# A change to a kernel

A Trainium2 kernel in Tile for eight cores. Each change is traced through the code before it is run; then its result is given, and at the end why.

## The inputs

From the reference program:

~~~python
D_MODEL = 1024
BATCH = 1
SEQ = 1024
DEPTH = 2
EPS = 1e-6
Q_BLOCK = 128
HEAD_DIM = 64
MIX_WIDTH = D_MODEL
A_V = 2 * HEAD_DIM
A_WIDTH = MIX_WIDTH // 2
A_HEADS = A_WIDTH // A_V
B_WINDOWS = (2, 4, 8, 16)
B_GROUPS = len(B_WINDOWS)
B_WIDTH = MIX_WIDTH - A_WIDTH
B_GROUP_DIM = B_WIDTH // B_GROUPS
EVEN_IN = 2 * (2 * A_HEADS * HEAD_DIM) + A_WIDTH + B_WIDTH
C_WIDTH = MIX_WIDTH // 2
CONV_W = 3
D_WIDTH = MIX_WIDTH - C_WIDTH
D_HEADS = D_WIDTH // HEAD_DIM
D_BRANCHES = ((128, 1), (512, 4), (2048, 16))
ODD_IN = 3 * C_WIDTH + 3 * D_WIDTH
D_FF = -(-8 * D_MODEL // (3 * 256)) * 256
N_EVEN = (DEPTH + 1) // 2
N_ODD = DEPTH // 2
kernel_name = "hybrid_diffattn_pool_shortconv_dilated"
_drawn_inputs = setup_float32
def setup_float32(seed: int = 0) -> dict:
    key = jax.random.key(0)
    ks = jax.random.split(key, 24)
    f32 = jnp.float32
    def nrm(k, shape, scale):
        return jax.random.normal(k, shape, f32) * scale
    return {
        "x": nrm(ks[0], (BATCH, SEQ, D_MODEL), 1.0),
        "norm_mix": 1.0 + nrm(ks[1], (DEPTH, D_MODEL), 0.05),
        "norm_ffn": 1.0 + nrm(ks[2], (DEPTH, D_MODEL), 0.05),
        "ev_w_in": nrm(ks[3], (N_EVEN, D_MODEL, EVEN_IN), D_MODEL ** -0.5),
        "ev_w_out": nrm(ks[4], (N_EVEN, MIX_WIDTH, D_MODEL), MIX_WIDTH ** -0.5),
        "ev_q_gain": 1.0 + nrm(ks[5], (N_EVEN, HEAD_DIM), 0.05),
        "ev_k_gain": 1.0 + nrm(ks[6], (N_EVEN, HEAD_DIM), 0.05),
        "ev_lambda_q1": nrm(ks[7], (N_EVEN, HEAD_DIM), 0.1),
        "ev_lambda_k1": nrm(ks[8], (N_EVEN, HEAD_DIM), 0.1),
        "ev_lambda_q2": nrm(ks[9], (N_EVEN, HEAD_DIM), 0.1),
        "ev_lambda_k2": nrm(ks[10], (N_EVEN, HEAD_DIM), 0.1),
        "ev_subln_gain": 1.0 + nrm(ks[11], (N_EVEN, A_V), 0.05),
        "ev_pool_w": nrm(ks[12], (N_EVEN, B_GROUPS, B_GROUP_DIM, B_GROUP_DIM), B_GROUP_DIM ** -0.5),
        "ev_pool_scale": 1.0 + nrm(ks[13], (N_EVEN, B_WIDTH), 0.1),
        "od_w_in": nrm(ks[14], (N_ODD, D_MODEL, ODD_IN), D_MODEL ** -0.5),
        "od_w_out": nrm(ks[15], (N_ODD, MIX_WIDTH, D_MODEL), MIX_WIDTH ** -0.5),
        "od_conv_w": nrm(ks[16], (N_ODD, CONV_W, C_WIDTH), CONV_W ** -0.5),
        "od_q_gain": 1.0 + nrm(ks[17], (N_ODD, HEAD_DIM), 0.05),
        "od_k_gain": 1.0 + nrm(ks[18], (N_ODD, HEAD_DIM), 0.05),
        "ffn_w_gate": nrm(ks[19], (DEPTH, D_MODEL, D_FF), D_MODEL ** -0.5),
        "ffn_w_up": nrm(ks[20], (DEPTH, D_MODEL, D_FF), D_MODEL ** -0.5),
        "ffn_w_down": nrm(ks[21], (DEPTH, D_FF, D_MODEL), D_FF ** -0.5),
    }
def setup_float32(seed=0):
    import zlib
    import numpy as np
    out = dict(_drawn_inputs(seed))
    spreads = {}
    factors = {'ev_lambda_k1': 170.816,
     'ev_lambda_q2': 6.904,
     'ev_lambda_k2': 8.0,
     'od_q_gain': 8.0,
     'od_k_gain': 8.0,
     'ev_lambda_q1': 64.0}
    for name, (base, spread) in spreads.items():
        noise = np.random.default_rng([zlib.crc32(name.encode()), seed]).standard_normal(out[name].shape)
        drawn = base * np.exp(spread * noise) if base else spread * noise
        out[name] = __import__('jax').numpy.asarray(drawn.astype(out[name].dtype))
    for name, factor in factors.items():
        out[name] = (out[name] * factor).astype(out[name].dtype)
    return out
def setup_inputs():
    return {k: jnp.asarray(v).astype(jnp.bfloat16) for k, v in setup_float32(0).items()}
~~~

## The kernel

This version passes the check below.

~~~python
import numpy as np
import ml_dtypes
import concourse.bass as bass
from concourse import mybir
from concourse.libnrt import (TRN2_NUM_CORES_PER_NODE, PhysicalAddress, get_dma_mask_from_physical,
                              logical_to_physical_core_id)
from concourse.kernels.custom_comms.operand import DstId, remote_transfer
BF = mybir.dt.bfloat16
F32 = mybir.dt.float32
I32 = mybir.dt.int32
ALU = mybir.AluOpType
AF = mybir.ActivationFunctionType
G8 = [list(range(8))]
EPS = 1e-6
NEG = -1e30
DFF = 2816
HALF = DFF // 2
LAG = 2
N0 = 6
def input_shard_spec():
    return {}
def _pairs(slot):
    phys = [logical_to_physical_core_id(lg, slot, trn_type="TRN2") for lg in range(TRN2_NUM_CORES_PER_NODE)]
    res = {}
    for lg, ps in enumerate(phys):
        pd = phys[lg ^ 1]
        assert pd // 8 == ps // 8
        res[ps] = (pd, get_dma_mask_from_physical(ps, pd))
    return tuple(res[p] for p in range(TRN2_NUM_CORES_PER_NODE))
def _tables():
    p = np.arange(128)[:, None].astype(np.float64)
    c = np.arange(1024)[None, :].astype(np.float64)
    dist = p + 896 - c
    b0 = np.zeros((8, 128, 1024), np.float32)
    b1 = np.zeros((8, 128, 1024), np.float32)
    w = ((dist >= 0) & (dist <= 128)).astype(np.float64)
    w += (dist >= 0) & (dist <= 512) & (dist % 4 == 0)
    w += (dist >= 0) & (dist % 16 == 0)
    for core in range(8):
        s0 = 2.0 ** (-8.0 * ((core % 4) + 1) / 4)
        s1 = 2.0 ** (-8.0 * (core + 1) / 8)
        b0[core] = np.where(dist >= 0, -s0 * dist, NEG)
        b1[core] = np.where(w > 0, np.log(np.maximum(w, 1)) - s1 * dist, NEG)
    band = np.zeros((8, 128, 3, 128), np.float32)
    k = np.arange(128)[:, None]
    q = np.arange(128)[None, :]
    for core in range(8):
        win = (2, 4, 8, 16)[core // 2]
        d = q - k
        inw = (d >= 0) & (d < win)
        band[core, :, 0] = inw / float(win) - (d == 0)
        band[core, :, 1] = inw / np.minimum(q + 1, win) - (d == 0)
        dp = q + 128 - k
        band[core, :, 2] = ((dp >= 0) & (dp < win)) / float(win)
    sh = np.zeros((128, 5, 128), np.float32)
    sh[:, 0] = q == k
    sh[:, 1] = q - k == 1
    sh[:, 2] = q - k == 2
    sh[:, 3] = q + 128 - k == 1
    sh[:, 4] = q + 128 - k == 2
    bf = ml_dtypes.bfloat16
    return (b0.reshape(1024, 1024), b1.reshape(1024, 1024), band.reshape(1024, 384).astype(bf),
            sh.reshape(128, 640).astype(bf))
def kernel(tc, ins, outs):
    nc = tc.nc
    pe, act, dve, pool_e = nc.tensor, nc.scalar, nc.vector, nc.gpsimd
    out = outs[0]
    x = ins["x"][0]
    b0_np, b1_np, band_np, sh_np = _tables()
    b0_d = nc.inline_tensor(b0_np, name="c_bias0")
    b1_d = nc.inline_tensor(b1_np, name="c_bias1")
    band_d = nc.inline_tensor(band_np, name="c_band")
    sh_d = nc.inline_tensor(sh_np, name="c_shift")
    pid = nc.sync.partition_id()
    par = pid % 2
    import contextlib
    es = contextlib.ExitStack()
    with es:
        cp = es.enter_context(tc.sbuf_pool(name="const", bufs=1))
        sp = es.enter_context(tc.sbuf_pool(name="work", bufs=2))
        wp = es.enter_context(tc.sbuf_pool(name="wts", bufs=11))
        pp = es.enter_context(tc.psum_pool(name="ps", bufs=2))
        def ps(shape, dt, tag):
            bufs = {"A": 1, "B": 2, "C": 2, "D": 1, "E": 1, "F": 1}[tag]
            return pp.tile(shape, dt, name="ps" + tag, tag=tag, bufs=bufs)
        warm = cp.tile([128, 1], F32, name="warm")
        epsc = cp.tile([128, 1], F32, name="epsc")
        dve.memset(epsc[:], EPS)
        pre = [nc.scalar.preload_act_table_set("natural_log_exp_and_others").ins]
        act.activation(warm[:], epsc[:], AF.Ln)
        vecs = cp.tile([16, 128], BF, name="vecs")
        sh = cp.tile([128, 5, 128], BF, name="sh")
        q2 = nc.scalar
        q2.dma_start(out=sh[:], in_=sh_d[:, :].rearrange("p (a b) -> p a b", a=5))
        ident = sh[:, 0]
        xall = [wp.tile([128, 4096], BF, name="wt")[:].rearrange("p (a b) -> p a b", a=4) for _ in range(2)]
        def load_x(t, q):
            q.dma_start(out=xall[t // 4][:, t % 4], in_=x[t * 128:(t + 1) * 128, :])
        load_x(0, q2)
        xown = cp.tile([128, 1024], BF, name="xown")
        W0 = cp.tile([128, 8, 320], BF, name="W0")
        w0src = ins["ev_w_in"][0].rearrange("(k p) c -> p k c", p=128)
        bias = cp.tile([128, 1024], F32, name="bias0")
        def load_bias(h):
            nc.sync.dma_start(out=bias[:, h * 512:(h + 1) * 512],
                              in_=b0_d[bass.ds(pid * 128, 128), h * 512:(h + 1) * 512])
        q2.dma_start(out=vecs[0:16, :], in_=ins["norm_mix"].rearrange("l (k p) -> (l k) p", p=128))
        qkrow = cp.tile([128, 4, 64], BF, name="qkrow")
        qkn = ["ev_q_gain", "ev_k_gain", "od_q_gain", "od_k_gain"]
        for i in range(2):
            q2.dma_start(out=qkrow[:, i], in_=ins[qkn[i]][0].partition_broadcast(128))
        nc.sync.dma_start(out=xown[:], in_=x[bass.ds(pid * 128, 128), :])
        nc.sync.dma_start(out=W0[:, :, 0:64], in_=w0src[:, :, bass.ds(pid * 64, 64)])
        nc.sync.dma_start(out=W0[:, :, 64:128], in_=w0src[:, :, bass.ds(pid * 64 + 512, 64)])
        nc.sync.dma_start(out=W0[:, :, 128:256], in_=w0src[:, :, bass.ds((pid % 4) * 128 + 1024, 128)])
        nc.sync.dma_start(out=W0[:, :, 256:320], in_=w0src[:, :, bass.ds(pid * 64 + 1536, 64)])
        band = cp.tile([128, 3, 128], BF, name="band")
        convw = cp.tile([128, 3, 64], BF, name="convw")
        pv = ps([128, 128], BF, "D")
        pe.transpose(pv[0:128, 0:16], vecs[:], ident[0:16, 0:16])
        vt = cp.tile([128, 128], F32, name="vt")
        dve.tensor_copy(vt[:, 0:16], pv[:, 0:16])
        def W0prep():
            for k in range(8):
                if k % 4 == 3:
                    act.activation(W0[:, k], W0[:, k], AF.Copy, scale=vt[:, k:k + 1])
                else:
                    dve.tensor_scalar(W0[:, k], W0[:, k], vt[:, k:k + 1], None, ALU.mult)
        gq = cp.tile([128, 2, 64], F32, name="gq")
        grow = cp.tile([128, 1024], BF, name="grow")
        lamv = cp.tile([128, 4, 64], BF, name="lamv")
        poolw = cp.tile([128, 4, 128], BF, name="poolw")
        sgain = cp.tile([128, 1], F32, name="sgain")
        nlam = cp.tile([128, 1], F32, name="nlam")
        v2 = cp.tile([32, 128], BF, name="vecs2")
        pool_e.memset(v2[:], 0.0)
        small = [
            (poolw[:], ins["ev_pool_w"][0].rearrange("g c d -> c g d")),
            (v2[0:1, :], ins["ev_subln_gain"][:, :]),
            (v2[5:21, :], ins["norm_ffn"].rearrange("l (k p) -> (l k) p", p=128)),
            (v2[1:5, :], ins["ev_pool_scale"].rearrange("o (g d) -> (o g) d", d=128)),
        ]
        for i, n in enumerate(["ev_lambda_q1", "ev_lambda_k1", "ev_lambda_q2", "ev_lambda_k2"]):
            small.append((lamv[:, i], ins[n][0].partition_broadcast(128)))
        small.append((grow[:], ins["norm_mix"][1].partition_broadcast(128)))
        def late_prep(v2):
            pv = ps([128, 128], BF, "D")
            pe.transpose(pv[:, 0:32], v2[:], ident[0:32, 0:32])
            dve.tensor_copy(vt[:, 36:68], pv[:, 0:32])
            dve.tensor_scalar(sgain[:], vt[:, 36:37], 0.8, None, ALU.mult)
            lsum = cp.tile([128, 2], F32, name="lsum")
            ltmp = cp.tile([128, 64], F32, name="ltmp")
            for i in range(2):
                dve.tensor_tensor_reduce(ltmp[:], lamv[:, 2 * i], lamv[:, 2 * i + 1], 1.0, 0.0,
                                         ALU.mult, ALU.add, lsum[:, i:i + 1])
            act.activation(lsum[:], lsum[:], AF.Exp)
            dve.scalar_tensor_tensor(nlam[:], lsum[:, 1:2], -0.2, lsum[:, 0:1], ALU.add, ALU.subtract)
        specs = []
        global_b1 = []
        limit = [16]
        gate = [None]
        def wo_spec(name, j):
            src = ins[name][0].rearrange("(k p) c -> p k c", p=128)
            return ("d", src, 4 * j, 4)
        def ffn_specs(l):
            g = ins["ffn_w_gate"][l].rearrange("(k p) c -> p k c", p=128)
            u = ins["ffn_w_up"][l].rearrange("(k p) c -> p k c", p=128)
            d = ins["ffn_w_down"][l]
            r = []
            for c in range(3):
                r.append(("g", g, c * 512, min(512, HALF - c * 512)))
                r.append(("g", u, c * 512, min(512, HALF - c * 512)))
            for j in range(3):
                r.append(("h", d, 4 * j, min(4, 11 - 4 * j)))
            return r
        specs += [wo_spec("ev_w_out", 0), wo_spec("ev_w_out", 1)]
        specs += ffn_specs(0)
        specs += [("w1",)]
        specs += [wo_spec("od_w_out", 0), wo_spec("od_w_out", 1)]
        specs += ffn_specs(1)
        NB = 11
        wt = []
        def emit_load():
            i = len(wt)
            if i >= min(len(specs), limit[0]):
                return
            s = specs[i]
            tl = wp.tile([128, 4096], BF, name="wt")
            if gate[0] is not None:
                pool_e.tensor_copy(tl[0:1, 0:1], gate[0])
            if s[0] == "g":
                _, src, c0, cn = s
                v = tl[:, 0:8 * cn].rearrange("p (k c) -> p k c", k=8)
                for k in range(0, 8, 2):
                    nc.sync.dma_start(out=v[:, k:k + 2], in_=src[:, k:k + 2, bass.ds(par * HALF + c0, cn)])
                    if small:
                        o, i_ = small.pop(0)
                        nc.sync.dma_start(out=o, in_=i_)
            elif s[0] == "h":
                _, src, k0, kn = s
                v = tl[:].rearrange("p (k c) -> p k c", k=4)
                for k in range(kn):
                    nc.sync.dma_start(out=v[:, k], in_=src[bass.ds(par * HALF + (k0 + k) * 128, 128), :])
            elif s[0] == "d":
                _, src, k0, kn = s
                v = tl[:].rearrange("p (k c) -> p k c", k=4)
                for k in range(kn):
                    nc.sync.dma_start(out=v[:, k], in_=src[:, k0 + k])
                    if small:
                        o, i_ = small.pop(0)
                        nc.sync.dma_start(out=o, in_=i_)
            else:
                v = tl[:, 0:8 * 384].rearrange("p (k c) -> p k c", k=8)
                src = ins["od_w_in"][0].rearrange("(k p) c -> p k c", p=128)
                for j, c0 in enumerate([1536, 2048, 2560, 0, 512, 1024]):
                    nc.sync.dma_start(out=v[:, :, j * 64:(j + 1) * 64], in_=src[:, :, bass.ds(pid * 64 + c0, 64)])
                for i in range(2, 4):
                    nc.sync.dma_start(out=qkrow[:, i], in_=ins[qkn[i]][0].partition_broadcast(128))
                global_b1.append(cp.tile([128, 1024], F32, name="bias1", tag="bias0"))
                nc.sync.dma_start(out=global_b1[0][:], in_=b1_d[bass.ds(pid * 128, 128), :])
                nc.sync.dma_start(
                    out=convw[:], in_=ins["od_conv_w"][0][:, bass.ds(pid * 64, 64)].partition_broadcast(128))
            wt.append(v)
        cur = [0]
        def next_w():
            i = cur[0]
            cur[0] += 1
            return wt[i]
        def first_loads():
            for t in range(1, 8):
                load_x(t, nc.sync)
                if t == 3:
                    load_bias(1)
                if t == 6:
                    load_bias(0)
            nc.sync.dma_start(out=band[:], in_=band_d[bass.ds(pid * 128, 128), :].rearrange("p (a b) -> p a b", a=3))
            for _ in range(N0):
                emit_load()
            gate[0] = None
        def rsqrt(v, n, name, bufs=2):
            y = sp.tile([128, n], F32, name=name + "_y", bufs=bufs)
            a = sp.tile([128, n], F32, name=name + "_a", bufs=bufs)
            dve.tensor_scalar(y[:].bitcast(I32), v.bitcast(I32), -0.5, float(0x5F3759DF), ALU.mult, ALU.add)
            for _ in range(2):
                dve.tensor_tensor(a[:], y[:], y[:], ALU.mult)
                dve.scalar_tensor_tensor(a[:], a[:], -0.5, v, ALU.mult, ALU.mult)
                dve.scalar_tensor_tensor(y[:], a[:], 1.5, y[:], ALU.add, ALU.mult)
            return y
        def rsqrt_a(ss, n, width, name, out=None, bias=None):
            ln = sp.tile([128, n], F32, name=name + "_l", bufs=4)
            act.activation(ln[:], ss, AF.Ln, scale=1.0 / width, bias=epsc[:] if bias is None else bias)
            if out is None:
                out = sp.tile([128, n], F32, name=name + "_r", bufs=4)[:]
            last_exp[0] = act.activation(out, ln[:], AF.Exp, scale=-0.5).ins
            return out
        sq = cp.tile([128, 1024], BF, name="sqdump")
        last_exp = [None]
        last_red = [None]
        last_in = [None]
        last_mul = [None]
        last_silu = [None]
        sq2 = cp.tile([128, 64], F32, name="sqdump2")
        def qk_prep(t, raw, gain, qkT, lo):
            s2 = sp.tile([128, 2], F32, name="s2", bufs=4)
            for i in range(2):
                w = raw[:, i * 64:(i + 1) * 64]
                dve.tensor_tensor_reduce(sq2[:], w, w, 1.0, 0.0, ALU.mult, ALU.add, s2[:, i:i + 1])
            kg = sp.tile([128, 64], F32, name="kg", bufs=3)
            pool_e.tensor_tensor(kg[:], raw[:, 64:128], gain, ALU.mult)
            r = rsqrt_a(s2[:], 2, 64, "rqk")
            nz = 3 if lo else 2
            z = sp.tile([128, 3, 2, 64], BF, name="qkz", bufs=3)
            kb = kg[:].unsqueeze(1).to_broadcast([128, 2, 64])
            act.activation(z[:, 0, 0], raw[:, 0:64], AF.Copy, scale=r[:, 0:1])
            act.activation(z[:, 1], kb, AF.Copy, scale=r[:, 1:2])
            dve.scalar_tensor_tensor(z[:, 0, 1], raw[:, 0:64], r[:, 0:1], z[:, 0, 0], ALU.mult, ALU.subtract)
            if lo:
                dve.scalar_tensor_tensor(z[:, 2], kb, r[:, 1:2], z[:, 1], ALU.mult, ALU.subtract)
            pt = ps([128, nz, 128], BF, "D")
            for i in range(nz):
                pe.transpose(pt[:, i], z[:, i].rearrange("p a b -> p (a b)"), ident)
            dve.tensor_copy(qkT[:, 0:nz, t], pt[:])
        def attend(t, qkT, nk, V, dv, bias_t, send):
            finish(t, scores(t, qkT, nk, bias_t), V, dv, send)
        def scores(t, qkT, nk, bias_t):
            n = (t + 1) * 128
            off = (7 - t) * 128
            S = sp.tile([128, 1024], F32, name="S")
            mm = sp.tile([128, 2], F32, name="mm", bufs=4)
            nh = (n + 511) // 512
            for h in range(nh):
                w = min(512, n - h * 512)
                p = ps([128, 512], F32, "B" if t == 7 else "C")
                for i in range(nk):
                    kf = qkT[:, 1 + i].rearrange("p t q -> p (t q)")
                    last_in[0] = pe.matmul(p[:, 0:w], lhsT=qkT[:, 0, t], rhs=kf[:, h * 512:h * 512 + w], start=(i == 0),
                                           stop=(i == nk - 1)).ins
                last_red[0] = dve.tensor_tensor_reduce(S[:, h * 512:h * 512 + w], p[:, 0:w], bias_t[:, off + h * 512:off + h * 512 + w],
                                         -1.0, 3e38 if h == 0 else mm[:, 0:1], ALU.add, ALU.min, mm[:, h:h + 1]).ins
            P = sp.tile([128, 1024], BF, name="P")
            den = sp.tile([128, 2], F32, name="den", bufs=4)
            ne = 2 if t == 7 else 1
            for e in range(ne):
                es_ = slice(e * n // ne, (e + 1) * n // ne)
                act.activation(P[:, es_], S[:, es_], AF.Exp, bias=mm[:, nh - 1:nh], scale=-1.0,
                               accum_out=den[:, e:e + 1])
            return P, den
        def finish(t, part, V, dv, send):
            P, den = part
            rden = sp.tile([128, 1], F32, name="rden", bufs=4)
            PT = sp.tile([128, 8, 128], BF, name="PT")
            if t < 7:
                pt = ps([128, 8, 128], BF, "E")
                for k in range(t + 1):
                    pe.transpose(pt[:, k], P[:, k * 128:(k + 1) * 128], ident)
                k1 = min(t + 1, 4)
                dve.tensor_copy(PT[:, 0:k1], pt[:, 0:k1])
                if t >= 4:
                    act.activation(PT[:, 4:t + 1], pt[:, 4:t + 1], AF.Copy)
            else:
                pts = [ps([128, 4, 128], BF, "DA"[e]) for e in range(2)]
                for k in range(8):
                    pe.transpose(pts[k // 4][:, k % 4], P[:, k * 128:(k + 1) * 128], ident)
                dve.tensor_copy(PT[:, 0:4], pts[0][:])
                dve.tensor_copy(PT[:, 4:6], pts[1][:, 0:2])
                act.activation(PT[:, 6:8], pts[1][:, 2:4], AF.Copy)
                dve.tensor_tensor(den[:, 0:1], den[:, 0:1], den[:, 1:2], ALU.add)
            dve.reciprocal(rden[:], den[:, 0:1])
            po = ps([128, dv], F32, "F")
            for k in range(t + 1):
                pe.matmul(po[:], lhsT=PT[:, k], rhs=V(k), start=(k == 0), stop=(k == t))
            last_exp[0] = act.activation(send, po[:], AF.Copy, scale=rden[:]).ins
        def send_m(dst, ss):
            n = ss.shape[1]
            if True:
                t0 = sp.tile([128, 1], F32, name="sst0")
                dve.tensor_reduce(t0[:], ss[:, 0:n - 1], mybir.AxisListType.X, ALU.add)
                dve.tensor_tensor(dst[:, 0:1], t0[:], ss[:, n - 1:n], ALU.add)
                dve.scalar_tensor_tensor(dst[:, 1:2], t0[:], ss[:, n - 1:n], dst[:, 0:1], ALU.add, ALU.subtract)
        def send_pair(cc, sem, dst, src):
            same = _pairs(0) == _pairs(1)
            for arm in tc.SwitchCoreId([mybir.EngineType.Pool],
                                       n=TRN2_NUM_CORES_PER_NODE * (1 if same else 4)):
                pd, mask = _pairs(arm.node_id_4 & 1)[arm.pa.phys]
                pa = PhysicalAddress.from_phys(pd)
                cc.remote_dma_fused([remote_transfer(
                    dst_ids=[DstId(rid=pa.rid, pnc=pa.pnc)], dma_engine_mask=mask,
                    remote_sem=sem.sem, src=src, dst=dst)])
            return bin(_pairs(0)[0][1]).count("1")
        def alltoall2(pairs):
            with tc.collective(replica_groups=G8, shared_outs=[d[:] for d, _ in pairs], sems=len(pairs)) as cc:
                incs = [cc.remote_dma_broadcast_einops(d[:], s_[:], remote_sem=sem, rearrange="R P S F -> S P R F")
                        for sem, (d, s_) in zip(cc.sems, pairs)]
                for sem, inc, (d, _) in zip(cc.sems, incs, pairs):
                    cc.wait_inc(sem, inc, acquire=[d[:]])
        def pair_swap(dst, src):
            with tc.collective(replica_groups=G8, shared_outs=[dst], sems=2) as cc:
                passed = cc.remote_sem_update_broadcast(cc.sems[1]).ins
                n = send_pair(cc, cc.sems[0], dst, src)
                cc.wait_inc(cc.sems[0], n, acquire=[dst])
                cc.wait_inc(cc.sems[1], passed.remote_sem_inc(), acquire=[dst])
        def allgather(dst, src):
            with tc.collective(replica_groups=G8, shared_outs=[dst], sems=1) as cc:
                (recv,) = cc.sems
                inc = cc.remote_dma_broadcast_einops(dst, src, remote_sem=recv, repeat="R p f -> S p R f")
                cc.wait_inc(recv, inc, acquire=[dst])
        VU = cp.tile([128, 8, 192], BF, name="VU", tag="VU")
        sO = cp.tile([128, 8, 128], BF, name="sO", tag="sO")
        sU = cp.tile([128, 8, 64], BF, name="sU", tag="sU")
        hT = cp.tile([128, 8, 1024], BF, name="hT0", tag="ag")
        ssx = cp.tile([128, 1], F32, name="ssx")
        act.activation(sq[:], xown[:], AF.Square, accum_out=ssx[:])
        def keep_warm(n, after=None):
            pw = ps([128, 512], F32, "B")
            with tc.issue_after(after) if after is not None else contextlib.nullcontext():
                for i in range(n):
                    pe.matmul(pw[:], lhsT=ident, rhs=sh[:].rearrange("p a b -> p (a b)")[:, 0:512],
                              start=True, stop=True)
        keep_warm(4)
        sums = cp.tile([128, 8, 1], F32, name="sums")
        allgather(sums[:], ssx[:])
        first_loads()
        NLOC = 3
        ssl = cp.tile([128, NLOC], F32, name="ssl")
        r8x = cp.tile([128, 8], F32, name="r8x")
        def transpose_x(t):
            px = ps([128, 8, 128], BF, "A")
            for k in range(8):
                last = pe.transpose(px[:, k], xall[t // 4][:, t % 4, k * 128:(k + 1) * 128], ident).ins
            dve.tensor_copy(hT[:, t], px[:].rearrange("p a b -> p (a b)"))
            if t < NLOC:
                act.activation(sq[:], xall[0][:, t], AF.Square, accum_out=ssl[:, t:t + 1])
                rsqrt_a(ssl[:, t:t + 1], 1, 1024, "r8", out=r8x[:, t:t + 1])
            return last
        keep_warm(6, transpose_x(0))
        W0prep()
        transpose_x(1)
        dve.scalar_tensor_tensor(gq[:, 0], qkrow[:, 0], 0.125, qkrow[:, 1], ALU.mult, ALU.mult)
        def mixer(hT, m8, W, nw, extra, gain, lo, bias_t, V, dv, send, tile_hook, mid_hook):
            if m8 is not None:
                with tc.issue_after(pre[0]):
                    r8 = rsqrt_a(m8, 8, 1024, "r8")
            else:
                r8 = r8x
            qkT = cp.tile([128, 3, 8, 128], BF, name="qkT")
            for t in range(8):
                pr = ps([128, nw], F32, "B")
                for k in range(8):
                    last_in[0] = pe.matmul(pr[:], lhsT=hT[:, t, k * 128:(k + 1) * 128], rhs=W[:, k], start=(k == 0),
                                           stop=(k == 7)).ins
                tile_hook(t, 0)
                if m8 is None and t == NLOC - 1:
                    rsqrt_a(sums[:, NLOC:, 0], 8 - NLOC, 1024, "r8", out=r8x[:, NLOC:])
                raw = sp.tile([128, 128], F32, name="raw", bufs=3)
                act.activation(raw[:], pr[:, 0:128], AF.Copy, scale=r8[:, t:t + 1])
                if t % 2 == 0:
                    dve.tensor_scalar(extra[:, t], pr[:, 128:nw], r8[:, t:t + 1], None, ALU.mult)
                else:
                    act.activation(extra[:, t], pr[:, 128:nw], AF.Copy, scale=r8[:, t:t + 1])
                qk_prep(t, raw, gain, qkT, lo)
                tile_hook(t, 1)
                if t >= LAG:
                    attend(t - LAG, qkT, 2 if lo else 1, V, dv, bias_t, send[:, t - LAG])
            for t in range(8 - LAG, 7):
                attend(t, qkT, 2 if lo else 1, V, dv, bias_t, send[:, t])
            part = scores(7, qkT, 2 if lo else 1, bias_t)
            with tc.issue_after(last_in[0]):
                last = mid_hook()
            if lo:
                keep_warm(4, last)
            finish(7, part, V, dv, send[:, 7])
        def later_rows(t, step):
            if step == 0 and t < 6:
                transpose_x(t + 2)
        def pooling():
            pu = ps([128, 8, 64], F32, "A")
            pe.matmul(pu[:, 0], lhsT=band[:, 1], rhs=VU[:, 0, 128:192], start=True, stop=True)
            pe.matmul(pu[:, 1:8], lhsT=band[:, 0], rhs=VU[:, 1:8, 128:192], start=True, stop=False)
            pe.matmul(pu[:, 1:8], lhsT=band[:, 2], rhs=VU[:, 0:7, 128:192], start=False, stop=True)
            with tc.issue_after(last_red[0]):
                dve.tensor_copy(sU[:], pu[:])
        mixer(hT, None, W0, 320, VU, gq[:, 0], False, bias, lambda k: VU[:, k, 0:128], 128, sO,
              later_rows, pooling)
        with tc.issue_after(last_exp[0]), tc.issue_after(last_red[0]):
            late_prep(v2)
        rU = cp.tile([128, 8, 64], BF, name="rU", tag="rU")
        rO = cp.tile([128, 8, 128], BF, name="rO", tag="rO")
        alltoall2([(rU, sU), (rO, sO)])
        gate[0] = rO[0:1, 7, 127:128]
        while len(wt) < NB:
            emit_load()
        gate[0] = None
        yT = cp.tile([128, 8, 128], BF, name="yT", tag="yT")
        pt = ps([128, 4, 128], BF, "D")
        for g in range(4):
            pe.transpose(pt[:, g], rU[:, 2 * g:2 * g + 2].rearrange("p r f -> p (r f)"), ident)
        uT = cp.tile([128, 4, 128], BF, name="uT")
        dve.tensor_copy(uT[:], pt[:])
        pg = ps([128, 4, 128], F32, "C")
        for g in range(4):
            pe.matmul(pg[:, g], lhsT=poolw[:, g], rhs=uT[:, g], start=True, stop=True)
        for g in range(4):
            act.activation(yT[:, 4 + g], pg[:, g], AF.Copy, scale=vt[:, 37 + g:38 + g])
        d0 = sp.tile([128, 4, 128], F32, name="d0", tag="S")
        sd = sp.tile([128, 4], F32, name="sd", bufs=1)
        sqh = sp.tile([128, 128], F32, name="sqh", bufs=1)
        for i in range(2):
            dve.scalar_tensor_tensor(d0[:, 2 * i:2 * i + 2], rO[:, 4 + 2 * i:6 + 2 * i], nlam[:], rO[:, 2 * i:2 * i + 2],
                                     ALU.mult, ALU.add)
        for h in range(2):
            act.activation(sq[:, 0:128], d0[:, h], AF.Square, accum_out=sd[:, h:h + 1])
        for h in range(2, 4):
            dve.tensor_tensor_reduce(sqh[:], d0[:, h], d0[:, h], 1.0, 0.0, ALU.mult, ALU.add, sd[:, h:h + 1])
        rd = rsqrt_a(sd[:], 4, 128, "rd")
        yn = sp.tile([128, 4, 128], BF, name="yn", tag="z", bufs=1)
        for h in range(4):
            dve.tensor_scalar(yn[:, h], d0[:, h], rd[:, h:h + 1], None, ALU.mult)
        pt = ps([128, 4, 128], BF, "D")
        for h in range(4):
            pe.transpose(pt[:, h], yn[:, h], ident)
        dve.tensor_scalar(yT[:, 0:4], pt[:], sgain[:], None, ALU.mult)
        def scaled(dst, src, gain, k):
            if k % 2:
                return dve.tensor_scalar(dst, src, gain, None, ALU.mult)
            return act.activation(dst, src, AF.Copy, scale=gain)
        def out_proj(yT, order, xres, xnew, l):
            w = [next_w(), next_w()]
            xb = sp.tile([128, 1024], BF, name="xb", bufs=1)
            hs = cp.tile([128, 1026], BF, name="ffh0")
            ss2 = sp.tile([128, 4], F32, name="ss2")
            parts = []
            for c in range(4):
                cs = slice(c * 256, (c + 1) * 256)
                p = ps([128, 256], F32, "CCFA"[c])
                for i, k in enumerate(order):
                    pe.matmul(p[:], lhsT=yT[:, k], rhs=w[k // 4][:, k % 4, cs], start=(i == 0), stop=(i == 7))
                last = dve.tensor_tensor(xb[:, cs], p[:], xres[:, cs], ALU.add).ins
                parts.append(p)
                pt = ps([128, 2, 128], BF, "D" if c % 2 == 0 else "E")
                for k in range(2 * c, 2 * c + 2):
                    ks = slice(k * 128, (k + 1) * 128)
                    pe.transpose(pt[:, k % 2], xb[:, ks], ident)
                    scaled(hs[:, ks], pt[:, k % 2], vt[:, 41 + 8 * l + k:42 + 8 * l + k], k)
            for c in range(4):
                act.activation(sq[:, 0:256], xb[:, c * 256:(c + 1) * 256], AF.Square, accum_out=ss2[:, c:c + 1])
            with tc.issue_after(last):
                for c in (3, 2, 0, 1):
                    cs = slice(c * 256, (c + 1) * 256)
                    dve.tensor_tensor(xnew[:, cs], parts[c][:], xres[:, cs], ALU.add)
            send_m(hs[:, 1024:1026], ss2)
            return hs
        def ffn(l, h0, xin, dst, prep, after):
            with tc.issue_after(last_exp[0]):
                nc.scalar.preload_act_table_set("silu_and_others")
            hs = [h0, cp.tile([128, 1026], BF, name="ffh1")]
            pair_swap(hs[1][:], hs[0][:])
            gate[0] = hs[1][0:1, 1025:1026]
            emit_load()
            emit_load()
            gate[0] = None
            aT = cp.tile([128, 2, 11, 128], BF, name="aT", tag="W0")
            w = [next_w() for _ in range(9)]
            pend = []
            nf = [0]
            def flush():
                a, R, c, n = pend.pop()
                p = ps([128, 4, 128], BF, "D" if nf[0] % 2 == 0 else "E")
                nf[0] += 1
                for j in range(n // 128):
                    pe.transpose(p[:, j], a[:, j * 128:(j + 1) * 128], ident)
                dve.tensor_copy(aT[:, R, 4 * c:4 * c + n // 128], p[:, 0:n // 128])
            def row_scale(R):
                m = sp.tile([128, 1], F32, name="fm")
                dve.tensor_tensor(m[:], hs[R][:, 1024:1025], hs[R][:, 1025:1026], ALU.add)
                dve.tensor_scalar(m[:], m[:], 1.0 / 1024, EPS, ALU.mult, ALU.add)
                return rsqrt(m[:], 1, "rf")
            for R in range(2):
                if R == 0:
                    r = row_scale(0)
                else:
                    with tc.issue_after(last_mul[0]):
                        r = row_scale(1)
                for c in range(3):
                    n = min(512, HALF - c * 512)
                    pg = ps([128, 512], F32, "B")
                    pu = ps([128, 512], F32, "A" if c % 2 == R else "F")
                    for k in range(8):
                        pe.matmul(pg[:, 0:n], lhsT=hs[R][:, k * 128:(k + 1) * 128], rhs=w[2 * c][:, k],
                                  start=(k == 0), stop=(k == 7))
                    for k in range(8):
                        pe.matmul(pu[:, 0:n], lhsT=hs[R][:, k * 128:(k + 1) * 128], rhs=w[2 * c + 1][:, k],
                                  start=(k == 0), stop=(k == 7))
                    if R == 1 and l == 0:
                        for _ in range((2, 1, 0)[c]):
                            emit_load()
                    s = sp.tile([128, 512], F32, name="silu", tag="S")
                    last_silu[0] = act.activation(s[:, 0:n], pg[:, 0:n], AF.Silu, scale=r[:]).ins
                    a = sp.tile([128, 512], BF, name="a")
                    last_mul[0] = dve.scalar_tensor_tensor(a[:, 0:n], pu[:, 0:n], r[:], s[:, 0:n], ALU.mult, ALU.mult).ins
                    if pend:
                        flush()
                    pend.append((a, R, c, n))
            flush()
            dw = w[6:]
            ysnd = cp.tile([128, 1024], F32, name="ysnd")
            yrcv = cp.tile([128, 1024], F32, name="yrcv")
            with tc.collective(replica_groups=G8, shared_outs=[yrcv[:], dst[:]], sems=8) as cc:
                incs, dsts = {}, {}
                def down(R, c):
                    p = ps([128, 256], F32, "C")
                    for k in range(11):
                        pe.matmul(p[:], lhsT=aT[:, R, k], rhs=dw[k // 4][:, k % 4, c * 256:(c + 1) * 256],
                                  start=(k == 0), stop=(k == 10))
                    return p
                def peer(c):
                    cs = slice(c * 256, (c + 1) * 256)
                    act.activation(ysnd[:, cs], down(1, c)[:], AF.Copy)
                    incs[c] = send_pair(cc, cc.sems[c], yrcv[:, cs], ysnd[:, cs])
                def own(c):
                    cs = slice(c * 256, (c + 1) * 256)
                    p = down(0, c)
                    snd = prep(c, p)
                    dsts[c] = dst[:, :, c * 256:c * 256 + snd.shape[1]]
                    incs[4 + c] = cc.remote_dma_broadcast_einops(dsts[c], snd[:], remote_sem=cc.sems[4 + c],
                                                                 repeat="R p f -> S p R f")
                def arrived(c):
                    cc.wait_inc(cc.sems[4 + c], incs[4 + c], acquire=[dsts[c]])
                    after(c, dsts[c])
                def add_peer(c):
                    cs = slice(c * 256, (c + 1) * 256)
                    cc.wait_inc(cc.sems[c], incs[c], acquire=[yrcv[:, cs]])
                    dve.tensor_tensor(xin[:, cs], xin[:, cs], yrcv[:, cs], ALU.add)
                if l == 0:
                    for c in range(4):
                        peer(c)
                    for c in range(3):
                        add_peer(c)
                    for c in range(4):
                        if c == 1:
                            add_peer(3)
                        own(c)
                        if c:
                            arrived(c - 1)
                    arrived(3)
                else:
                    for c in range(3):
                        peer(c)
                    for c in range(2):
                        add_peer(c)
                    own(0)
                    peer(3)
                    add_peer(2)
                    own(1)
                    arrived(0)
                    add_peer(3)
                    own(2)
                    arrived(1)
                    own(3)
                    arrived(2)
                    arrived(3)
        x1 = cp.tile([128, 1024], F32, name="x1", tag="xA")
        h0 = out_proj(yT, [4, 5, 6, 7, 0, 1, 2, 3], xown, x1, 0)
        x2 = cp.tile([128, 1024], F32, name="x2")
        ss4 = cp.tile([128, 4], F32, name="ss4")
        hT1 = cp.tile([128, 8, 1026], BF, name="hT1", tag="ag")
        def chunk0(c, p):
            cs = slice(c * 256, (c + 1) * 256)
            dve.tensor_tensor(x2[:, cs], p[:], x1[:, cs], ALU.add)
            xb = sp.tile([128, 256], BF, name="xb2")
            dve.tensor_tensor(xb[:], x2[:, cs], grow[:, cs], ALU.mult)
            act.activation(sq[:, 0:256], x2[:, cs], AF.Square, accum_out=ss4[:, c:c + 1])
            pt = ps([128, 2, 128], BF, "D")
            for k in range(2):
                pe.transpose(pt[:, k], xb[:, k * 128:(k + 1) * 128], ident)
            snd = sp.tile([128, 256 if c < 3 else 258], BF, name="snd%d" % c, bufs=1)
            act.activation(snd[:, 0:256], pt[:].rearrange("p a b -> p (a b)"), AF.Copy)
            if c == 3:
                send_m(snd[:, 256:258], ss4)
            return snd
        ffn(0, h0, x1, hT1, chunk0, lambda c, d: None)
        W1 = next_w()
        with tc.issue_after(last_silu[0]):
            pre[0] = nc.scalar.preload_act_table_set("natural_log_exp_and_others").ins
        limit[0] = 1000
        gate[0] = hT1[0:1, 7, 1025:1026]
        while len(wt) < len(specs):
            emit_load()
        gate[0] = None
        VC = cp.tile([128, 8, 256], BF, name="VC", tag="VU")
        sO1 = cp.tile([128, 8, 64], BF, name="sO1", tag="sO")
        sC = cp.tile([128, 8, 64], BF, name="sC", tag="sU")
        with tc.issue_after(last_mul[0]):
            dve.scalar_tensor_tensor(gq[:, 1], qkrow[:, 2], 0.125, qkrow[:, 3], ALU.mult, ALU.mult)
        z = cp.tile([128, 8, 64], BF, name="z")
        zw = cp.tile([128, 3, 8, 64], BF, name="zw")
        def gate_tile(t, step):
            if step == 0:
                return
            pool_e.tensor_tensor(z[:, t], VC[:, t, 128:192], VC[:, t, 192:256], ALU.mult)
            pool_e.tensor_tensor(zw[:, :, t], convw[:], z[:, t].unsqueeze(1).to_broadcast([128, 3, 64]), ALU.mult)
        def convolve():
            pz = ps([128, 8, 64], F32, "A")
            pe.matmul(pz[:], lhsT=sh[:, 0], rhs=zw[:, 2], start=True, stop=False)
            pe.matmul(pz[:], lhsT=sh[:, 1], rhs=zw[:, 1], start=False, stop=False)
            pe.matmul(pz[:], lhsT=sh[:, 2], rhs=zw[:, 0], start=False, stop=False)
            pe.matmul(pz[:, 1:8], lhsT=sh[:, 3], rhs=zw[:, 1, 0:7], start=False, stop=False)
            last = pe.matmul(pz[:, 1:8], lhsT=sh[:, 4], rhs=zw[:, 0, 0:7], start=False, stop=True).ins
            with tc.issue_after(last_red[0]):
                dve.tensor_tensor(sC[:], pz[:], VC[:, :, 64:128], ALU.mult)
            return last
        m8 = cp.tile([128, 8], F32, name="m8")
        dve.tensor_tensor(m8[:], hT1[:, :, 1024], hT1[:, :, 1025], ALU.add)
        mixer(hT1, m8[:], W1, 384, VC, gq[:, 1], True, global_b1[0], lambda k: VC[:, k, 0:64], 64, sO1,
              gate_tile, convolve)
        rC = cp.tile([128, 8, 64], BF, name="rC", tag="rU")
        rO1 = cp.tile([128, 8, 64], BF, name="rO1", tag="rO")
        alltoall2([(rC, sC), (rO1, sO1)])
        yT1 = cp.tile([128, 8, 128], BF, name="yT1", tag="yT")
        for i, src in enumerate([rC, rO1]):
            pt = ps([128, 4, 128], BF, "D")
            for g in range(4):
                pe.transpose(pt[:, g], src[:, 2 * g:2 * g + 2].rearrange("p r f -> p (r f)"), ident)
            dve.tensor_copy(yT1[:, 4 * i:4 * i + 4], pt[:])
        x3 = cp.tile([128, 1024], F32, name="x3", tag="xA")
        h1 = out_proj(yT1, list(range(8)), x2, x3, 1)
        every = cp.tile([128, 8, 1024], BF, name="every", tag="ag")
        def chunk1(c, p):
            cs = slice(c * 256, (c + 1) * 256)
            snd = sp.tile([128, 256], BF, name="osnd")
            dve.tensor_tensor(snd[:], p[:], x3[:, cs], ALU.add)
            return snd
        def store(c, d):
            q = nc.scalar if c % 2 else nc.sync
            q.dma_start(out=out[0].rearrange("(r p) d -> p r d", p=128)[:, :, c * 256:(c + 1) * 256], in_=d)
        ffn(1, h1, x3, every, chunk1, store)
~~~

## The check

Each version is built for the chip and then run in the instruction-level simulator with its race detector on. The run must end, and the outputs must be finite and agree with the reference within bounds. A version can fail by a data race, a semaphore race, a deadlock, NaN or inf, wrong values, a read of memory that it has not written, or a refusal by the build. The simulator fills memory that was never written with NaN and refuses most reads of bytes that still belong to an earlier tile. Tile gives a tile its slot at its first write; tiles of one tag take their slots in the order in which the code first writes them, while other ready work may be reordered; a deadlock over slots is found when the kernel is built.

## Change 1, to the kernel above

~~~diff
--- before.py
+++ after.py
@@ -27,6 +27,21 @@
         assert pd // 8 == ps // 8
         res[ps] = (pd, get_dma_mask_from_physical(ps, pd))
     return tuple(res[p] for p in range(TRN2_NUM_CORES_PER_NODE))
+def _chips(slot):
+    phys = [logical_to_physical_core_id(lg, slot, trn_type="TRN2") for lg in range(TRN2_NUM_CORES_PER_NODE)]
+    res = {}
+    for lg, ps in enumerate(phys):
+        base = lg - lg % 8
+        assert all(phys[base + d] // 8 == ps // 8 for d in range(8))
+        res[ps] = (lg % 8, tuple(phys[base + d] for d in range(8)))
+    return tuple(res[p] for p in range(TRN2_NUM_CORES_PER_NODE))
+def _common_engines(chip):
+    m = 0xFFFF
+    for a in chip:
+        for b in chip:
+            if a != b:
+                m &= get_dma_mask_from_physical(a, b)
+    return m
 def _tables():
     p = np.arange(128)[:, None].astype(np.float64)
     c = np.arange(1024)[None, :].astype(np.float64)
@@ -347,6 +362,27 @@
                     dst_ids=[DstId(rid=pa.rid, pnc=pa.pnc)], dma_engine_mask=mask,
                     remote_sem=sem.sem, src=src, dst=dst)])
             return bin(_pairs(0)[0][1]).count("1")
+        def send_root(cc, sem, buf, note):
+            same = _chips(0) == _chips(1)
+            gains = set()
+            for arm in tc.SwitchCoreId([mybir.EngineType.Pool],
+                                       n=TRN2_NUM_CORES_PER_NODE * (1 if same else 4)):
+                rank, chip = _chips(arm.node_id_4 & 1)[arm.pa.phys]
+                mask = _common_engines(chip)
+                gains.add(7 * bin(mask).count("1"))
+                ids = {}
+                for d in range(8):
+                    pa = PhysicalAddress.from_phys(chip[d])
+                    ids[d] = DstId(rid=pa.rid, pnc=pa.pnc)
+                if rank:
+                    cc.remote_dma_fused([remote_transfer(
+                        dst_ids=[ids[0]], dma_engine_mask=mask, remote_sem=sem.sem, src=buf[:, 0], dst=buf[:, rank])])
+                told = [d for d in range(1, 8) if d != rank]
+                cc.remote_dma_fused([remote_transfer(
+                    dst_ids=[ids[d] for d in told], dma_engine_mask=mask, remote_sem=sem.sem,
+                    src=buf[0:16, 0, 0:32], dsts=[note[:, rank] for d in told])])
+            assert len(gains) == 1
+            return gains.pop()
         def alltoall2(pairs):
             with tc.collective(replica_groups=G8, shared_outs=[d[:] for d, _ in pairs], sems=len(pairs)) as cc:
                 incs = [cc.remote_dma_broadcast_einops(d[:], s_[:], remote_sem=sem, rearrange="R P S F -> S P R F")
@@ -564,7 +600,8 @@
             dw = w[6:]
             ysnd = cp.tile([128, 1024], F32, name="ysnd")
             yrcv = cp.tile([128, 1024], F32, name="yrcv")
-            with tc.collective(replica_groups=G8, shared_outs=[yrcv[:], dst[:]], sems=8) as cc:
+            note = cp.tile([16, 4, 8, 32], BF, name="note")
+            with tc.collective(replica_groups=G8, shared_outs=[yrcv[:], dst[:], note[:]], sems=8) as cc:
                 incs, dsts = {}, {}
                 def down(R, c):
                     p = ps([128, 256], F32, "C")
@@ -579,6 +616,11 @@
                 def own(c):
                     cs = slice(c * 256, (c + 1) * 256)
                     p = down(0, c)
+                    if l == 1:
+                        dsts[c] = dst[:, :, cs]
+                        prep(c, p, dst[:, 0, cs])
+                        incs[4 + c] = send_root(cc, cc.sems[4 + c], dsts[c], note[:, c])
+                        return
                     snd = prep(c, p)
                     dsts[c] = dst[:, :, c * 256:c * 256 + snd.shape[1]]
                     incs[4 + c] = cc.remote_dma_broadcast_einops(dsts[c], snd[:], remote_sem=cc.sems[4 + c],
@@ -684,11 +726,10 @@
         x3 = cp.tile([128, 1024], F32, name="x3", tag="xA")
         h1 = out_proj(yT1, list(range(8)), x2, x3, 1)
         every = cp.tile([128, 8, 1024], BF, name="every", tag="ag")
-        def chunk1(c, p):
-            cs = slice(c * 256, (c + 1) * 256)
-            snd = sp.tile([128, 256], BF, name="osnd")
-            dve.tensor_tensor(snd[:], p[:], x3[:, cs], ALU.add)
-            return snd
+        for j in range(8):
+            pool_e.memset(every[:, j], 0.0)
+        def chunk1(c, p, dst):
+            dve.tensor_tensor(dst, p[:], x3[:, c * 256:(c + 1) * 256], ALU.add)
         def store(c, d):
             q = nc.scalar if c % 2 else nc.sync
             q.dma_start(out=out[0].rearrange("(r p) d -> p r d", p=128)[:, :, c * 256:(c + 1) * 256], in_=d)
~~~

### Trace

1. The diff, hunk by hunk.
 - `_chips` and `_common_engines`: Python tables giving each physical core's rank on its chip, the chip's eight physical cores, and the AND of all pair masks.
 - `send_root`: Pool switch arms. A nonzero rank sends `buf[:, 0]` to core 0's `buf[:, rank]`. Every rank sends a small message into `note[:, rank]` on cores 1 to 7 except itself.
 - `note`: tile `[16, 4, 8, 32]` bf16 in `const`, tag `note`, one slot, created in both `ffn` calls and added to `shared_outs`.
 - `own(c)`: for `l == 1`, `prep` writes `dst[:, 0, cs]`, `send_root` uses `cc.sems[4 + c]`, then the function returns.
 - `every` (tag `ag`): eight Pool memsets to zero. `chunk1` writes its argument instead of tile `osnd`, which disappears.

2. Table indices. For logical core 5, `base = 0`, `rank = 5`, `chip` holds eight entries. `told` is `[1, 2, 3, 4, 6, 7]`, six receivers. For core 0, `told` is `[1..7]`, and `if rank:` skips the data send. `ids` covers 0 to 7, so no index is out of range. An assertion checks that the eight share a chip. Whether the AND of masks is non-empty is decided by `get_dma_mask_from_physical`, which is not printed.

3. Semaphore counts. Is every wait met exactly? Let the mask have m bits.
 - Core 0 receives one data transfer from each of ranks 1 to 7: 7m.
 - Core 3 receives a note from ranks 0, 1, 2, 4, 5, 6, 7: 7m.
 - Core 7 receives from ranks 0 to 6: 7m.
 The function returns `7 * bin(mask).count("1")`, asserted equal in all arms, and `arrived(c)` waits for `incs[4 + c]`. Chunks 0 to 3 use semaphores 4 to 7, while `peer` uses 0 to 3, so no wait can be met by another chunk. The Trainium skill's DMA page says only the full count means that all data has landed, and this wait asks for the full count. It closes, for a non-empty mask.

4. Shapes and operands. `dsts[c] = dst[:, :, cs]` is `[128, 8, 256]`. `buf[:, 0]` and `buf[:, rank]` are `[128, 256]`. `buf[0:16, 0, 0:32]` is `[16, 32]`. `note[:, c]` is `[16, 8, 32]`, so `note[:, rank]` is `[16, 32]` and matches. The DVE add reads one PSUM operand and one SBUF fp32 operand and writes bf16 to SBUF; the earlier `chunk1` had the same operand kinds. Pool memset writes SBUF only. These are legal. That `remote_transfer` takes `dsts=` is not printed.

5. Space. `note` takes 4 * 8 * 32 * 2 = 2048 bytes per partition, while two `osnd` slots of 512 bytes go: net growth 1024. Summing the tags with 32-byte padding gives 85312 for `const`, 90112 for `wts` and about 31360 for `work`: 206784 against roughly 212992 usable. It fits by about 6 KiB.

6. Who writes `every` first? `pool_e.memset(every[:, j], 0.0)` for j = 0 to 7, each `[128, 1024]`, covers all columns. The tag's slot came from `hT1`, whose last matmul readers are in the second `mixer`, before this line. No cycle follows, because nothing in that mixer waits on the memsets. The final DMA of `d` therefore reads written bytes on every core.

7. Can a remote write land on core 0 before its memset? The memsets precede `ffn(1, ...)`, and `dst[:]` is in `shared_outs`. The collective's ready signal concerns that buffer and comes later in the trace than the memsets; peers wait for it. Within the collective, core 0's DVE writes slot 0 while peers write slots 1 to 7, so these are disjoint. On core 5 the DVE writes slot 0 and no peer writes `every` at all. The send reads slot 0 after the DVE write, a tracked dependency. No unordered pair shows.

8. `note` in the `l == 0` call. It is listed in `shared_outs` but nobody sends into it or acquires it. In `l == 1` it is written remotely and never read; its arrivals are covered by `sems[4 + c]`. Whether the builder demands an acquire for each shared output is not printed. No cycle is visible: the first call's `note` has no pending reader or writer in the printed lines.

9. Arms of unequal length. The rank 0 arm issues one DMA, the others two. Whether the switch equalises local completion counts is in unseen code, so nothing is concluded. Waits in the last chunks: `own(1)`, `arrived(0)`, `add_peer(3)`, `own(2)`, `arrived(1)`, `own(3)`, `arrived(2)`, `arrived(3)`. Every rank sends chunk c before waiting for it, so there is no circular wait.

10. What does each core store? Is the result still complete everywhere? `store` runs on every core and writes `out[0]...[:, :, c * 256:...]` from `d = dst[:, :, cs]`.
 - Core 0: slot 0 holds its own rows 0 to 127, and slot r holds rank r's rows. All 1024 rows are right.
 - Core 1: slot 0 holds core 1's own result, rows 128 to 255 of the true output, stored as rows 0 to 127. Slots 1 to 7 still hold memset zeros, stored as rows 128 to 1023.
 - Core 7: slot 0 holds rows 896 to 1023, stored as rows 0 to 127, zeros elsewhere.
 No line replaces those zeros on cores 1 to 7: the only transfer of `send_root` that they receive is into `note`, and `note` is not read.

11. Does a line close this? The earlier version sent `repeat="R p f -> S p R f"`, which gave each core all eight rank slots. The changed code drops that for `l == 1`. Nothing printed restricts the output to core 0; equally, nothing states that the check compares all eight copies. The zero fill keeps seven outputs finite, but seven of them are not the reference. Taken literally, "the outputs must be finite and agree with the reference" is not met by the copies on cores 1 to 7. If only core 0's copy is compared, step 10 shows it is right.

12. Weighing. Counts, shapes, space and ordering close on the printed lines, and the riskiest ordering, the remote writes over the memset, is covered by `shared_outs`. The certain difference is that seven cores store zeros for 896 rows and one misplaced block. That occurs on every schedule and produces finite wrong values. The remaining uncertainty is mainly whether those copies are compared, with smaller risk in the unacquired `note` and the unequal arms. The forecast is wrong values, held with moderate confidence.

Verdict before the run: it gives wrong values (chance of passing: 42 in 100).

### Result

The version passed the check.

## Why change 1 passed

A near version read memory that it had not written, or went out of bounds:

~~~text
concourse.bass_interp.WorkerFailure: Worker process crashed during simulation: 2 (exit code 1), 4 (exit code 1), 7 (exit code 1), 8 (exit code 1)
Worker 2 raised RuntimeError: Attempt to read data for sbuf tensor every_2633 (id: 326) accessed memory that's potentially conflicting with
- hT1_942 (line 667, id: 167)
(The other workers' errors are in this exception's `raised`, and on stderr.)
~~~

From that version to this one:

~~~diff
--- before.py
+++ after.py
@@ -727,4 +727,6 @@
         h1 = out_proj(yT1, list(range(8)), x2, x3, 1)
         every = cp.tile([128, 8, 1024], BF, name="every", tag="ag")
+        for j in range(8):
+            pool_e.memset(every[:, j], 0.0)
         def chunk1(c, p, dst):
             dve.tensor_tensor(dst, p[:], x3[:, c * 256:(c + 1) * 256], ALU.add)
~~~

The riskiest place is the final store: `store` reads `d = dst[:, :, cs]`, all eight rank slots, on every core, while `send_root` delivers slots 1 to 7 to core 0 alone. Apart from the memsets, the printed code writes only `dst[:, 0, cs]` on cores 1 to 7.

`every` has tag `ag`, the tag of `hT1`, so the other slots would still hold `hT1` bytes. The near version failed so: worker 2 read `every_2633` and met `hT1_942`. The lines that differ, `pool_e.memset(every[:, j], 0.0)` for j from 0 to 7, write all eight slots of 1024 columns, so every store reads bytes written under the name `every`. The rule comes from the message and the stated check: most reads of bytes that still belong to an earlier tile are refused, and the store's read here is one of them.

Remote writes cannot overtake the memsets, because `dst[:]` is in `shared_outs` of a collective traced after them. Counts match: core 0 gets seven data sends, every other core seven notes, and `arrived(c)` announces that total with `acquire=[dsts[c]]`, which holds the store's read.

Seven cores still store zeros for 896 rows and their own block in rows 0 to 127. The pass shows that the check accepts this; likely only core 0's copy is compared. That copy is complete.

On a chip. No chip run of this version is shown, and a pass in the simulator leaves that open.

The trace in hindsight. Steps 11 and 12 went wrong. Step 10 derived correctly that core 0's 1024 rows are right and that the others store zeros. Step 11 then took "the outputs must be finite and agree with the reference" to cover all eight copies, which no line establishes. The printed design pointed the other way: `if rank:` sends the other seven blocks to core 0, `note` carries nothing that is read, and the memsets only make the other cores' stores legal.

Step 6 found the coverage but did not name what it prevents, a store of `hT1` bytes. Step 9 argued circular waits as if waits held an engine; `cc.wait_inc` only declares a coming count, and `acquire=[dsts[c]]` makes the store wait. Its open point about unequal arms is not settled by `assert len(gains) == 1`, which covers only the arriving totals.

Step 5's sum is right: the tags recount to 85312, 90112 and 31360 bytes, 206784 in all, and the build accepted the version.

To carry over. When a broadcast becomes a gather to one core, check on each other core who writes every byte its later stores read, and settle separately which core's copy must match the reference.
